# A change to a kernel

A Trainium2 kernel in Tile for eight cores. Each change is traced through the code before it is run; then its result is given, and at the end why.

## The inputs

From the reference program:

~~~python
D_MODEL = 1024
BATCH = 1
SEQ = 512
DEPTH = 2
DA_HEADS = 4
DA_QK_DIM = 64
DA_V_DIM = 2 * DA_QK_DIM
RET_HEADS = 4
RET_QK_DIM = 64
RET_V_DIM = 64
RET_CHUNK = 128
SC_WIDTH = 256
SC_GROUPS = 4
CONV_W = 3
D_FF = 2816
REL_BUCKETS = 32
REL_MAX_DIST = 128
ROPE_THETA = 10000.0
Q_BLOCK = 128
EPS = 1e-6
N_BRANCH = 3
DA_QK_W = DA_HEADS * 2 * DA_QK_DIM
DA_V_W = DA_HEADS * DA_V_DIM
RET_QK_W = RET_HEADS * RET_QK_DIM
RET_V_W = RET_HEADS * RET_V_DIM
IN_SPLITS = (DA_QK_W, DA_QK_W, DA_V_W,
             RET_QK_W, RET_QK_W, RET_V_W, RET_V_W,
             SC_WIDTH, SC_WIDTH, SC_WIDTH,
             N_BRANCH * D_MODEL)
IN_WIDTH = 2 * DA_QK_W + DA_V_W + 2 * RET_QK_W + 2 * RET_V_W + 3 * SC_WIDTH + N_BRANCH * D_MODEL
kernel_name = "hybrid_gated_diffattn_retention_shortconv"
_drawn_inputs = setup_float32
def setup_float32(seed: int = 0) -> dict:
    key = jax.random.key(0)
    ks = jax.random.split(key, 24)
    f32 = jnp.float32
    nrm = lambda k, shape, s: jax.random.normal(k, shape, f32) * s
    gain = lambda k, shape: 1.0 + 0.05 * jax.random.normal(k, shape, f32)
    return {
        "x": nrm(ks[0], (BATCH, SEQ, D_MODEL), 1.0),
        "rel_bias": nrm(ks[1], (REL_BUCKETS, DA_HEADS), 0.5),
        "norm_mix_g": gain(ks[2], (DEPTH, D_MODEL)),
        "w_in": nrm(ks[3], (DEPTH, D_MODEL, IN_WIDTH), D_MODEL ** -0.5),
        "b_gate": nrm(ks[4], (DEPTH, N_BRANCH * D_MODEL), 0.02),
        "da_q_norm_g": gain(ks[5], (DEPTH, DA_QK_DIM)),
        "da_k_norm_g": gain(ks[6], (DEPTH, DA_QK_DIM)),
        "da_lambda": nrm(ks[7], (DEPTH, 4, DA_QK_DIM), 0.1),
        "da_subln_g": gain(ks[8], (DEPTH, DA_V_DIM)),
        "ret_norm_g": gain(ks[9], (DEPTH, RET_V_DIM)),
        "sc_conv_w": nrm(ks[10], (DEPTH, CONV_W, SC_WIDTH), CONV_W ** -0.5),
        "sc_conv_b": nrm(ks[11], (DEPTH, SC_WIDTH), 0.02),
        "w_branch_da": nrm(ks[12], (DEPTH, DA_V_W, D_MODEL), DA_V_W ** -0.5),
        "w_branch_ret": nrm(ks[13], (DEPTH, RET_V_W, D_MODEL), RET_V_W ** -0.5),
        "w_branch_sc": nrm(ks[14], (DEPTH, SC_WIDTH, D_MODEL), SC_WIDTH ** -0.5),
        "w_out": nrm(ks[15], (DEPTH, D_MODEL, D_MODEL), 0.5 * D_MODEL ** -0.5),
        "norm_ffn_g": gain(ks[16], (DEPTH, D_MODEL)),
        "w_ffn_in": nrm(ks[17], (DEPTH, D_MODEL, 2 * D_FF), D_MODEL ** -0.5),
        "ffn_conv_w": nrm(ks[18], (DEPTH, CONV_W, D_FF), CONV_W ** -0.5),
        "ffn_conv_b": nrm(ks[19], (DEPTH, D_FF), 0.02),
        "w_ffn_out": nrm(ks[20], (DEPTH, D_FF, D_MODEL), 0.5 * D_FF ** -0.5),
    }
def setup_float32(seed=0):
    import zlib
    import numpy as np
    out = dict(_drawn_inputs(seed))
    spreads = {}
    factors = {'b_gate': 8.0,
     'da_q_norm_g': 3.538,
     'da_k_norm_g': 3.935,
     'da_subln_g': 3.94,
     'ret_norm_g': 4.405,
     'sc_conv_b': 7.136,
     'ffn_conv_b': 7.273}
    for name, (base, spread) in spreads.items():
        noise = np.random.default_rng([zlib.crc32(name.encode()), seed]).standard_normal(out[name].shape)
        drawn = base * np.exp(spread * noise) if base else spread * noise
        out[name] = __import__('jax').numpy.asarray(drawn.astype(out[name].dtype))
    for name, factor in factors.items():
        out[name] = (out[name] * factor).astype(out[name].dtype)
    return out
def setup_inputs():
    return {k: jnp.asarray(v).astype(jnp.bfloat16) for k, v in setup_float32(0).items()}
~~~

## The kernel

This version passes the check below. Parts that the changes do not touch are left out, as marked.

~~~python
import math
import numpy as np
import ml_dtypes
import concourse.bass as bass
from concourse import mybir
G8 = [list(range(8))]
AF = mybir.ActivationFunctionType
ALU = mybir.AluOpType
AX = mybir.AxisListType
BF = mybir.dt.bfloat16
F32 = mybir.dt.float32
HF = mybir.dt.float16
S, D, FF = 512, 1024, 2816
H = 2
TH = 4 // H
RW = 16 * TH
NG = 128 // RW
CW = D // NG
JB = CW // 128
NS = TH * 128
EW = 128 // NG
VW = 32 // NG
OW = EW + 2 * VW
EPS = 1e-6
PRIO = {
# ... lines 26 to 34 left out
    "rg": ((1.71, 8.1), (0.73, 5.62)),
    "sc": ((9.43, 4.09), (9.43, 4.09)),
    "ffn": ((10.46, 10.26), (10.46, 12.22)),
    "bulk": ((4.13, 7.38), (4.13, 6.83)),
    "gates": ((15.1, 8.74), (10.69, 8.74)),
}
FT = [(0, 128), (128, 128), (256, 96)]
def input_shard_spec():
    c8 = ("core_a", "core_b", "hbm")
    return {
        "rel_bias": (None, ("core_a", "core_b")),
        "sc_conv_w": (None, None, c8),
        "sc_conv_b": (None, c8),
        "ffn_conv_w": (None, None, c8),
        "ffn_conv_b": (None, c8),
        "w_ffn_out": (None, c8, None),
    }
def _bucket(n):
    nf = np.maximum(n, 1).astype(np.float32)
    large = 16 + (np.log(nf / np.float32(16)) / np.float32(math.log(8.0)) * np.float32(16)).astype(np.int32)
    return np.where(n < 16, n, np.minimum(large, 31))
# ... lines 56 to 81 left out
def kernel(tc, ins, outs):
    nc = tc.nc
    P, SP = nc.gpsimd, nc.sync
    class InOrder:
        def __init__(self, engine):
            self.engine, self.last = engine, None
        def __getattr__(self, name):
            f = getattr(self.engine, name)
            if name in ("dma_start", "partition_id"):
                return f
            def call(*args, **kw):
                inst = f(*args, **kw)
                if self.last is not None:
                    tc.add_manual_dep(inst.ins, self.last, mybir.DependencyInfo(mybir.DependencyClass.NoSync, mybir.DependencyReason.DATA), reason="issue order")
                self.last = inst.ins.name
                return inst
            return call
    V, A, T = InOrder(nc.vector), InOrder(nc.scalar), InOrder(nc.tensor)
    pid = SP.partition_id()
    tb = {k: nc.inline_tensor(v, name="tab_" + k) for k, v in _tables().items()}
    scratch = nc.dram_tensor("toep", [128, 640], BF)
    def coll(out, in_, kind, pat, stream, **sizes):
        with tc.collective(replica_groups=G8, shared_outs=[out], sems=1, stream=stream) as cc:
            (recv,) = cc.sems
            inc = cc.remote_dma_broadcast_einops(out, in_, remote_sem=recv, sizes=sizes or None, **{kind: pat})
            cc.wait_inc(recv, inc, acquire=[out])
    from contextlib import ExitStack
    with ExitStack() as es:
        cp = es.enter_context(tc.sbuf_pool(name="const", bufs=1))
# ... lines 111 to 118 left out
        xs = ap_.tile([64, D], BF, name="xs")
# ... lines 120 to 122 left out
        xr = [ap_.tile([128, CW], F32, name=f"xr{hf}") for hf in range(H)]
        idh = cp.tile([128, 128], HF, name="idh")
        A.dma_start(out=idh[:], in_=tb["idh"][:, :])
        vr = cp.tile([32, 128], BF, name="vr")
        A.dma_start(out=vr[0:16, :], in_=ins["norm_mix_g"].rearrange("l (k p) -> (l k) p", p=128))
        A.dma_start(out=vr[16:32, :], in_=ins["norm_ffn_g"].rearrange("l (k p) -> (l k) p", p=128))
        ones = cp.tile([1, 128], BF, name="ones")
        V.memset(ones[:], 1.0)
        mhalf = cp.tile([128, 8], F32, name="mhalf")
        V.memset(mhalf[:], -0.5)
        epsc = cp.tile([128, 1], F32, name="epsc")
        V.memset(epsc[:], EPS)
        warm = cp.tile([1, 1], F32, name="warm")
        A.preload_act_table_set("natural_log_exp_and_others")
        A.activation(warm[:], epsc[0:1, :], AF.Ln)
        idn = cp.tile([128, 128], BF, name="idn")
        V.tensor_copy(idn[:], idh[:])
        sel = cp.tile([128, 128], F32, name="sel")
        gcol = cp.tile([128, 32], F32, name="gcol")
        p_ = pt.tile([128, 512], BF, tag="tr", name="p_")
# ... lines 143 to 145 left out
        cs = cp.tile([128, 4, 128], HF, name="cs")
        dec = cp.tile([128, 512], BF, name="dec")
        qr = cp.tile([4, 64], BF, name="qr")
        scr = cp.tile([8, 32], BF, name="scr")
        fcr = cp.tile([8, 352], BF, name="fcr")
        lam_r = cp.tile([128, 2, 4, 64], BF, name="lam_r")
        bg = cp.tile([1, 2, 3, 128], BF, name="bg")
        gdaf = cp.tile([128, 2, 128], BF, name="gdaf")
        gref = cp.tile([128, 2, 64], BF, name="gref")
        rb = cp.tile([33, 1], BF, name="rb")
        oh = cp.tile([33, 640], BF, name="oh")
        rbb = cp.tile([33, 128], BF, name="rbb")
        tv = cp.tile([128, 640], BF, name="tv")
        Bt = cp.tile([128, 512], BF, name="Bt")
        qcol = cp.tile([64, 4], F32, name="qcol")
        qsc = cp.tile([128, 2], F32, name="qsc")
        sccol = cp.tile([32, 8], F32, name="sccol")
        fcol = cp.tile([128, 3, 8], F32, name="fcol")
        lp = cp.tile([128, 2, 2, 64], F32, name="lp")
        ls = cp.tile([128, 2, 2], F32, name="ls")
        nlam = cp.tile([128, 2], F32, name="nlam")
        gdas = cp.tile([128, 2, EW], F32, name="gdas")
        gres = cp.tile([128, 2, 2, VW], F32, name="gres")
        def consts_dma():
            V.memset(rb[32:33, :], -1e30)
            P.dma_start(out=rb[0:32, :], in_=ins["rel_bias"][:, :])
            P.dma_start(out=oh[:], in_=tb["oh"][:, :])
            P.dma_start(out=cs[:], in_=tb["cs"][:, :, :])
            P.dma_start(out=qr[0:2, :], in_=ins["da_q_norm_g"][:, :])
            P.dma_start(out=qr[2:4, :], in_=ins["da_k_norm_g"][:, :])
            P.dma_start(out=scr[0:6, :], in_=ins["sc_conv_w"].rearrange("l k c -> (l k) c"))
            P.dma_start(out=scr[6:8, :], in_=ins["sc_conv_b"][:, :])
        def consts_attn():
            V.tensor_copy(rbb[:], rb[:, 0:1].to_broadcast([33, 128]))
            pv = pb.tile([128, 2, 512], F32, tag="big", name="pv")
# ... lines 181 to 186 left out
            p_ = pt.tile([128, 512], BF, tag="tr", name="p_")
# ... lines 188 to 191 left out
            p_ = pt.tile([128, 512], BF, tag="tr", name="p_")
            T.transpose(p_[0:32, 0:8], scr[:], idn[0:8, 0:8])
            V.tensor_copy(sccol[:], p_[0:32, 0:8])
        def late_dma():
            SP.dma_start(out=fcr[0:6, :], in_=ins["ffn_conv_w"].rearrange("l k c -> (l k) c"))
            SP.dma_start(out=fcr[6:8, :], in_=ins["ffn_conv_b"][:, :])
            SP.dma_start(out=lam_r[:], in_=ins["da_lambda"].rearrange("l f d -> (l f d)").partition_broadcast(128).rearrange("p (l f d) -> p l f d", l=2, f=4))
            SP.dma_start(out=gdaf[:], in_=ins["da_subln_g"].rearrange("l d -> (l d)").partition_broadcast(128).rearrange("p (l d) -> p l d", l=2))
            SP.dma_start(out=gref[:], in_=ins["ret_norm_g"].rearrange("l d -> (l d)").partition_broadcast(128).rearrange("p (l d) -> p l d", l=2))
            SP.dma_start(out=sel[:], in_=tb["sel"][:, :])
        def consts_late():
            for i, (c0, cn) in enumerate(FT):
                yield "T", 0.1, {"acq": "tr"}
                p_ = pt.tile([128, 512], BF, tag="tr", name="p_")
# ... lines 206 to 222 left out
        gs = [ap_.tile([128, 2 + S], BF, name=f"gs{i}") for i in range(3)]
        for i in range(3):
            V.memset(gs[i][:, 0:2], 0.0)
        cx = ap_.tile([32, 2 + S], F32, name="cx")
        V.memset(cx[:, 0:2], 0.0)
        W = {}
        loads = []
        def load(out, in_, after=None):
            inst = SP.dma_start(out=out, in_=in_)
            if after:
                tc.add_manual_dep(inst.ins, after, mybir.DependencyInfo(mybir.DependencyClass.Sync, mybir.DependencyReason.DATA), reason="exchange first")
            depth = 3 if len(loads) > 23 else 7
            if len(loads) >= depth:
                tc.add_manual_dep(inst.ins, loads[-depth], mybir.DependencyInfo(mybir.DependencyClass.Sync, mybir.DependencyReason.DATA), reason="load depth")
            loads.append(inst.ins.name)
        def load_in(l, part, half=None):
            h = pid // 2
            if part == 0 and not half:
                W["in", l] = wp.tile([128, 8, 928], BF, tag="w_in", name="w_in")
# ... lines 242 to 257 left out
        def load_mid(l, part):
            if part == 0:
                wda = wp.tile([128, NG, D], BF, tag="w_da", name="w_da")
# ... lines 261 to 263 left out
                wre = wp.tile([8 * VW, NG, D], BF, tag="w_re", name="w_re")
# ... lines 265 to 267 left out
                wsc = wp.tile([128, 2, D], BF, tag="w_sc", name="w_sc")
                s = ins["w_branch_sc"][l].rearrange("(r w p) c -> r p w c", r=8, w=2)
                for r in range(8):
                    load(out=wsc[r * 16:(r + 1) * 16], in_=s[r])
                W["da", l], W["re", l], W["sc", l] = wda, wre, wsc
            else:
                wo = wp.tile([128, NG, JB, D], BF, tag="w_o", name="w_o")
# ... lines 275 to 280 left out
        def load_ffn(l):
            wf = wp.tile([128, 8, 704], BF, tag="w_f", name="w_f")
            src = ins["w_ffn_in"][l].rearrange("(k p) c -> p k c", p=128)
            for k in range(0, 8, 4):
                load(out=wf[:, k:k + 4, 0:352], in_=src[:, k:k + 4, bass.ds(pid * 352, 352)])
                load(out=wf[:, k:k + 4, 352:704], in_=src[:, k:k + 4, bass.ds(FF + pid * 352, 352)])
            w2 = wp.tile([128, 3, D], BF, tag="w_f2", name="w_f2")
            for i, (c0, cn) in enumerate(FT):
                load(out=w2[0:cn, i, :], in_=ins["w_ffn_out"][l, c0:c0 + cn, :])
            W["f", l], W["f2", l] = wf, w2
        HOP = {"T": 0.3, "V": 0.2, "A": 0.2, "P": 0.2}
        free = {"T": 0.0, "V": 0.0, "A": 0.0, "P": 0.0}
        slots = {"big": [0.0], "at": [0.0] * 3, "mx": [0.0], "tr": [0.0] * 2}
        done = {}
        tasks = []
        def prio(kind, l, hf):
            return PRIO[kind][l][hf]
        class Task:
            def __init__(self, key, gen, prio, at=0.0):
                self.key, self.gen, self.prio = key, gen, prio
                self.ready, self.engine = at, None
                self.ask = None
                self.step()
            def step(self):
                try:
                    self.ask = next(self.gen)
                except StopIteration:
                    self.ask = None
                    done[self.key] = self.ready
        def spawn(key, gen, prio, at=0.0):
            task = Task(key, gen, prio, at)
            if task.ask is not None:
                tasks.append(task)
            after(key) if task.ask is None else None
            return task
        clock = [0.0]
        TICK = 3.413
        columns = {}
        def pe_time(start, cost):
            now, left = start, cost / 0.5128
            while left > 1e-6:
                k = int(now / TICK)
                rate = 0.5128 if columns.get(k - 1, 0.0) >= 3.06 else 0.8333
                n = min(left, ((k + 1) * TICK - now) / rate + 1e-6)
                columns[k] = columns.get(k, 0.0) + n
                now += n * rate
                left -= n
            return now
        def drive():
            while tasks:
                best = None
                for n, task in enumerate(tasks):
                    ask = task.ask
                    if ask[0] == "W":
                        if any(k not in done for k in ask[1]):
                            continue
                        est = max([task.ready] + [done[k] + ask[2] for k in ask[1]])
                    else:
                        est = task.ready + (HOP[ask[0]] if ask[0] != task.engine else 0.0)
                        est = max(est, free[ask[0]])
                        if len(ask) > 2 and "acq" in ask[2]:
                            have = slots[ask[2]["acq"]]
                            if not have:
                                continue
                            est = max(est, min(have) + HOP["T"])
                    k = (est, task.prio, n)
                    if best is None or k < best[0]:
                        best = (k, task)
                (est, _, _), task = best
                ask = task.ask
                clock[0] = est
                if ask[0] == "W":
                    task.ready, task.engine = est, None
                    task.step()
                else:
                    opt = ask[2] if len(ask) > 2 else {}
                    if "acq" in opt:
                        have = slots[opt["acq"]]
                        have.remove(min(have))
                    end = pe_time(est, ask[1]) if ask[0] == "T" else est + ask[1]
                    free[ask[0]] = end
                    task.ready, task.engine = end, ask[0]
                    if "rel" in opt:
                        slots[opt["rel"]].append(end)
                    task.step()
                if task.ask is None:
                    tasks.remove(task)
                    after(task.key)
        hT = {}
        got = {}
        kv = {}
        frs = {}
        def gather(hf, hs, key):
            ht = ap_.tile([128, 8 * TH, 8, 16], HF, tag=f"hT{key}{hf}", name=f"hT{key}{hf}")
            with tc.collective(replica_groups=G8, shared_outs=[ht[:]], sems=2, stream=f"h{hf}") as cc:
                incs = []
                for recv, m in zip(cc.sems, (0, 4 * TH)):
                    incs.append(cc.remote_dma_broadcast_einops(ht[:, m:m + 4 * TH], hs[:, m:m + 4 * TH], remote_sem=recv, repeat="R p m a -> S p m R a"))
                for recv, inc, m in zip(cc.sems, incs, (0, 4 * TH)):
                    cc.wait_inc(recv, inc, acquire=[ht[:, m:m + 4 * TH]])
            return ht
        def first_norm():
            junk = wk.tile([64, 512], F32, tag="junk0", bufs=1, name="junk0")
            junk2 = wk.tile([64, 512], F32, tag="junk1", bufs=1, name="junk1")
            ss = sm.tile([128, 1], F32, tag="ss", name="ss")
            sv = sm.tile([128, 1], F32, tag="sv", name="sv")
            A.activation(junk[:, 0:512], xs[:, 0:512], AF.Square, scale=1.0 / 32, accum_out=ss[0:64])
            V.scalar_tensor_tensor(junk2[:], xs[:, 512:1024], 1.0 / D, xs[:, 512:1024], ALU.mult, ALU.mult, accum_out=sv[0:64])
            V.tensor_scalar(sv[0:64], sv[0:64], EPS, None, ALU.add)
            rs = sm.tile([128, 1], F32, tag="rs", name="rs")
            A.activation(rs[0:64], ss[0:64], AF.Ln, bias=sv[0:64])
            A.activation(rs[0:64], rs[0:64], AF.Exp, scale=-0.5)
            hb = wk.tile([64, D], HF, tag="hb0", bufs=1, name="hb0")
            A.preload_act_table_set("exp_and_others")
            V.tensor_scalar(hb[:], xs[:], rs[0:64], None, ALU.mult)
            tp = pt.tile([128, 512], HF, tag="tr", name="tp0")
            for j in range(8):
                T.transpose(tp[:, j * 64:(j + 1) * 64], hb[:, j * 128:(j + 1) * 128], idh[0:64, 0:64])
            for hf in range(H):
                if hf:
                    yield
                hs = wk.tile([128, 8, RW], HF, tag="hs", name="hs")
                V.tensor_tensor(
                    hs[:], tp[:].rearrange("p (k w) -> p k w", k=8)[:, :, hf * RW:(hf + 1) * RW],
                    gcol[:, 0:8].unsqueeze(2).to_broadcast([128, 8, RW]), ALU.mult,
                )
                hT["a", 0, hf] = gather(hf, hs[:].rearrange("p k (t a) -> p (k t) a", a=16), "a")
        def norm_and_gather(l, hf, gbase, key):
            x = xr[hf]
            yield "A", 0.4
            junk = wk.tile([128, CW], F32, tag="junk", name="junk")
            ss = sm.tile([128, 1], F32, tag="ss", name="ss")
            A.activation(junk[:], x[:], AF.Square, scale=1.0 / 32, accum_out=ss[:])
            yield "T", 0.25, {"acq": "tr"}
            pm = pt.tile([128, 512], F32, tag="tr", name="pm")
            T.matmul(pm[:, 0:1], lhsT=sel[:], rhs=ss[:], start=True, stop=True)
            yield "V", 0.07, {"rel": "tr"}
            ms = sm.tile([128, 1], F32, tag="ms", name="ms")
            V.tensor_scalar(ms[:], pm[:, 0:1], EPS, None, ALU.add)
            yield "P", 0.5
            rs = sm.tile([128, 1], F32, tag="rs", name="rs")
            P.tensor_tensor(rs[:], ms[:], mhalf[:, 0:1], ALU.pow)
            yield "V", 0.27
            hb = wk.tile([128, CW], HF, tag="hb", name="hb")
            V.tensor_scalar(hb[:], x[:], rs[:], None, ALU.mult)
            yield "T", 0.2, {"acq": "tr"}
            tp = pt.tile([128, 512], HF, tag="tr", name="tp")
            for j in range(JB):
                T.transpose(tp[:, j * 128:(j + 1) * 128], hb[:, j * 128:(j + 1) * 128], idh[:])
            yield "V", 0.34, {"rel": "tr"}
            hs = wk.tile([128, 8, RW], HF, tag="hs", name="hs")
            V.tensor_tensor(
                hs[:].rearrange("p (n j) w -> p j n w", n=NG),
                tp[:, 0:JB * 128].rearrange("p (j n w) -> p j n w", j=JB, n=NG),
                gcol[:, gbase:gbase + 8].rearrange("p (n j) -> p j n", n=NG).unsqueeze(3).to_broadcast([128, JB, NG, RW]),
                ALU.mult,
            )
            hT[key, l, hf] = gather(hf, hs[:].rearrange("p k (t a) -> p (k t) a", a=16), key)
        def h_rhs(ht, k):
            return ht[:, k * TH:(k + 1) * TH].rearrange("p t r a -> p (t r a)")
        def h_lhs(ht, k, t):
            return ht[:, k * TH + t].rearrange("p r a -> p (r a)")
        def bulk(l, hf):
            if l:
                yield "W", [("add", 0, hf)], 2.2
                yield "W", [("add", 0, hf), ("ffn", 0, 1)] + ([("bulk", 1, 0)] if hf else []), 0.0
            elif hf:
                yield "W", [("bulk", 0, 0)], 0.0
            w = W["in", l]
            ht = hT["a", l, hf]
            split = (l, hf) == (0, 1)
            tags = ("mx", "at") if split else ("big", None)
            prs = []
            order = [(t, k) for t in range(TH) for k in range(8)]
            if (l, hf) == (0, 0):
                order.sort(key=lambda tk: tk[1] // 4)
            if 1:
                for t, k in order:
                    if k % 2 == 0:
                        yield "T", 0.46, ({"acq": tags[t]} if k == 0 and tags[t] else {})
                    if (t, k) == (0, 0):
                        if hf == 0:
                            kv["k", l] = ap_.tile([128, S], HF, tag="kT", name="kT")
                            kv["v", l] = ap_.tile([128, 4, 160], BF, tag="vall", name="vall")
                        osd = wk.tile([128, NG, TH, OW], BF, tag="osd", name="osd")
                        got["osd", l, hf] = osd
                        if not split:
                            pr = pb.tile([128, 2, 512], F32, tag="big", name="pr")
                            prs = [(pr[:], 0, "big")]
                    if split and k == 0:
                        pr = (pa if t else px_).tile([128, 1, 512], F32, tag=tags[t], name="pr1")
                        prs.append((pr[:], t, tags[t]))
                    T.matmul(pr[:, 0 if split else t, 0:448], lhsT=h_lhs(ht, k, t), rhs=w[:, k, 0:448], start=k == 0, stop=k == 7)
            spawn(("qk", l, hf), qk_part(l, hf, prs, osd), prio("qk", l, hf), free["T"])
            yield "T", 1.05, {"acq": "at"}
            psc = pa.tile([128, 512], F32, tag="at", name="psc")
            for k in range(8):
                T.matmul(psc[0:96, 0:NS], lhsT=w[:, k, 448:544], rhs=h_rhs(ht, k), start=k == 0, stop=k == 7)
            spawn(("sc", l, hf), sc_part(l, hf, psc), prio("sc", l, hf), free["T"])
        def gates(l, hf):
            yield "W", [("bulk", l, hf)] + ([("gates", l, 0)] if hf else []), 0.0
            if (l, hf) == (0, 0):
                yield "W", [("gate weights",)], 0.0
            w = W["in", l]
            ht = hT["a", l, hf]
            osg = wk.tile([128, NG, TH, 3 * EW], BF, tag="osg", name="osg")
            for t in range(TH):
                for k in range(8):
                    if k % 2 == 0:
                        yield "T", 0.6 if k == 0 else 0.4, ({"acq": "at"} if k == 0 else {})
                    if k == 0:
                        pg = pa.tile([128, 512], F32, tag="at", name="pg")
                        T.matmul(pg[:, 0:384], lhsT=ones[:], rhs=bg[0:1, l].rearrange("p b c -> p (b c)"), start=True, stop=False)
                    T.matmul(pg[:, 0:384], lhsT=h_lhs(ht, k, t), rhs=w[:, k, 544:928], start=False, stop=k == 7)
                spawn(("gate", l, hf, t), gate_part(l, hf, osg, pg, t), prio("gate", l, hf), free["T"])
        def gate_part(l, hf, osg, pg, t):
            yield "A", 0.4, {"rel": "at"}
            A.activation(
                osg[:, :, t, :].rearrange("p n (b c) -> p n b c", b=3),
                pg[:, 0:384].rearrange("p (b n c) -> p n b c", b=3, n=NG), AF.Tanh, scale=0.5,
            )
            if t == TH - 1:
                yield "W", [("gate", l, hf, 0)], 0.0
                org = ap_.tile([128, 8, 3 * EW], BF, tag=f"org{hf}", name=f"org{hf}")
                coll(org[:], osg[:].rearrange("p n t c -> p (n t) c"), "rearrange", "R (S a) m c -> S (m a) R c", f"g{hf}", a=16)
                got["org", l, hf] = org
        def qk_part(l, hf, prs, osd):
            vall = kv["v", l]
            parts = [(pr[:, :, 0:256].rearrange("p t (x c) -> p t x c", x=2), pr, slice(t0, t0 + TH // len(prs))) for pr, t0, _ in prs]
            k_ = len(prs)
            d = lambda full: full / k_ + 0.1 * (k_ > 1)
            sq = wk.tile([128, TH, 2, 64], F32, tag="sq", name="sq")
            for qk, pr, ts in parts:
                yield "A", d(0.27)
                A.activation(sq[:, ts], qk[:, :, :, 0:64], AF.Square, scale=0.125)
            yield "V", 0.4
            ss = sm.tile([128, TH * 2], F32, tag="qss", name="qss")
            V.reduce_sum(ss[:].rearrange("p (t x) -> p t x", x=2), sq[:], axis=AX.X)
            V.tensor_scalar(ss[:], ss[:], EPS, None, ALU.add)
            yield "P", 0.0
            rs = sm.tile([128, TH * 2], F32, tag="qrs", name="qrs")
            P.tensor_tensor(rs[:], ss[:], mhalf[:, 0:TH * 2], ALU.pow)
            rt = wk.tile([128, TH, 32], F32, tag="rt", name="rt")
            for qk, pr, ts in parts:
                yield "A", d(0.32)
                A.copy(vall[:, hf * TH + ts.start:hf * TH + ts.stop, :], pr[:, :, 256:416])
                yield "A", d(0.1)
                A.activation(rt[:, ts], pr[:, :, 416:448], AF.Tanh, scale=0.5)
            qkb = wk.tile([128, TH, 2, 128], HF, tag="qkb", name="qkb")
            ct = cs[:, hf * TH:(hf + 1) * TH, :]
            ra = wk.tile([128, TH, 2, 64], F32, tag="ra", name="ra")
            rb_ = wk.tile([128, TH, 2, 64], F32, tag="rb_", name="rb_")
            for qk, pr, ts in parts:
                n = ts.stop - ts.start
                yield "V", d(0.34)
                V.tensor_tensor(ra[:, ts], qk[:, :, :, 64:128], ct[:, ts, 0:64].unsqueeze(2).to_broadcast([128, n, 2, 64]), ALU.mult)
                yield "V", d(0.4)
                V.tensor_tensor(rb_[:, ts, :, 0:32], qk[:, :, :, 96:128], ct[:, ts, 64:96].unsqueeze(2).to_broadcast([128, n, 2, 32]), ALU.mult)
                V.tensor_tensor(rb_[:, ts, :, 32:64], qk[:, :, :, 64:96], ct[:, ts, 96:128].unsqueeze(2).to_broadcast([128, n, 2, 32]), ALU.mult)
            for qk, pr, ts in parts:
                n = ts.stop - ts.start
                yield "V", d(0.34)
                V.tensor_tensor(
                    qkb[:, ts, :, 0:64], qk[:, :, :, 0:64],
                    rs[:].rearrange("p (t x) -> p t x", x=2)[:, ts].unsqueeze(3).to_broadcast([128, n, 2, 64]), ALU.mult,
                )
            yield "V", 0.34
            V.tensor_tensor(qkb[:, :, :, 64:128], ra[:], rb_[:], ALU.add)
            got["qkb", l, hf] = qkb
            spawn(("rg", l, hf), rg_part(osd, rt, prs), prio("rg", l, hf), free["V"])
        def rg_part(osd, rt, prs):
            for pr, t0, tag in prs:
                yield "V", 0.2 / len(prs), {"rel": tag}
                for t in range(TH // len(prs)):
                    V.scalar_tensor_tensor(
                        osd[:, :, t0 + t, EW + VW:EW + 2 * VW], rt[:, t0 + t, :].rearrange("p (n e) -> p n e", n=NG), 1.0,
                        pr[:, t, 416:448].rearrange("p (n e) -> p n e", n=NG), ALU.add, ALU.mult,
                    )
        def sc_part(l, hf, psc):
            scr3 = [wk.tile([32, NS], F32, tag=f"sc{n}", name=f"sc{n}") for n in range(3)]
            for n in (1, 2, 0):
                yield "A", 0.27, ({} if n else {"rel": "at"})
                A.copy(scr3[n][:], psc[n * 32:(n + 1) * 32, 0:NS])
            yield "V", 0.34
            o0 = hf * NS
            V.tensor_tensor(cx[:, 2 + o0:2 + o0 + NS], scr3[2][:], scr3[1][:], ALU.mult)
            yield "A", 0.27
            sy = wk.tile([32, NS], F32, tag="sy", name="sy")
            wc = lambda k: sccol[:, l * 3 + k:l * 3 + k + 1]
            A.activation(sy[:], cx[:, 2 + o0:2 + o0 + NS], AF.Identity, bias=sccol[:, 6 + l:7 + l], scale=wc(2))
            yield "V", 0.4
            V.scalar_tensor_tensor(sy[:], cx[:, 1 + o0:1 + o0 + NS], wc(1), sy[:], ALU.mult, ALU.add)
            yield "V", 0.4
            V.scalar_tensor_tensor(sy[:], cx[:, o0:o0 + NS], wc(0), sy[:], ALU.mult, ALU.add)
            yield "V", 0.4
            scs = wk.tile([32, 8, RW], BF, tag="scs", name="scs")
            for t in range(TH):
                V.tensor_tensor(
                    scs[:, :, t * 16:(t + 1) * 16],
                    scr3[0][:, t * 128:(t + 1) * 128].rearrange("p (s a) -> p s a", a=16),
                    sy[:, t * 128:(t + 1) * 128].rearrange("p (s a) -> p s a", a=16), ALU.mult,
                )
            scT = ap_.tile([128, 2, RW], BF, tag=f"scT{hf}", name=f"scT{hf}")
            coll(scT[:], scs[:], "rearrange", "R (w p) S c -> S (R p) w c", f"s{hf}", w=2)
            got["scT", l, hf] = scT
        def att(l, hf):
            yield "W", [("qk", l, hf)] + ([("kT", l, 0)] if hf else []), 0.0
            osd, qkb = got["osd", l, hf], got["qkb", l, hf]
            kT, vall = kv["k", l], kv["v", l]
            yield "T", 0.27, {"acq": "tr"}
            tq = pt.tile([128, 512], HF, tag="tr", name="tq")
            for x in range(2):
                for t in range(TH):
                    T.transpose(tq[:, x * NS + t * 128:x * NS + (t + 1) * 128], qkb[:, t, x, :], idh[:])
            yield "V", 0.26
            qT = wk.tile([128, NS], HF, tag="qT", name="qT")
            V.tensor_scalar(qT[:], tq[:, 0:NS], qsc[:, l:l + 1], None, ALU.mult)
            yield "A", 0.26, {"rel": "tr"}
            A.copy(kT[:, hf * NS:(hf + 1) * NS], tq[:, NS:2 * NS])
            done["kT", l, hf] = free["A"]
            rl = sm.tile([128, TH], F32, tag="rl", name="rl")
            po = {}
            for t in range(TH):
                spawn(("soft", l, hf, t), soft(l, hf, t, qT, kT, vall, rl, osd), prio("soft", l, hf), max(free["V"], free["A"]))
            rT = wk.tile([128, 4, NS], BF, tag="rT", name="rT")
            for j in range((hf + 1) * TH):
                t0 = max(0, j - hf * TH)
                n = NS - t0 * 128
                f0 = (hf * TH + t0 - j) * 128
                yield "T", n * 0.00052, {"acq": "at"}
                ps = pa.tile([128, 512], F32, tag="at", name="psr")
                T.matmul(ps[:, 0:n], lhsT=kT[64:128, j * 128:(j + 1) * 128], rhs=qT[64:128, t0 * 128:NS], start=True, stop=True)
                yield "V", 0.34 if n > 128 else 0.2, {"rel": "at"}
                V.tensor_tensor(rT[:, j, t0 * 128:NS], ps[:, 0:n], dec[:, f0:f0 + n], ALU.mult)
            yield "T", 0.1 + 0.1 * hf, {"acq": "at"}
            po = pa.tile([128, TH, 32], F32, tag="at", name="por")
            for t in range(TH):
                i = hf * TH + t
                for j in range(i + 1):
                    T.matmul(po[:, t, :], lhsT=rT[:, j, t * 128:(t + 1) * 128], rhs=vall[:, j, 128:160], start=j == 0, stop=j == i)
            yield "A", 0.15, {"rel": "at"}
            for t in range(TH):
                A.copy(osd[:, :, t, EW:EW + VW], po[:, t, :].rearrange("p (n e) -> p n e", n=NG))
            yield "W", [("soft", l, hf, 0), ("soft", l, hf, 1), ("rg", l, hf)], 0.0
            orx = ap_.tile([128, 8, OW], BF, tag=f"orx{hf}", name=f"orx{hf}")
            coll(orx[:], osd[:].rearrange("p n t c -> p (n t) c"), "rearrange", "R (S a) m c -> S (m a) R c", f"o{hf}", a=16)
            got["orx", l, hf] = orx
        def soft(l, hf, t, qT, kT, vall, rl, osd):
            i = hf * TH + t
            nk = (i + 1) * 128
            yield "T", 0.13 * (i + 1), {"acq": "at"}
            ps = pa.tile([128, 512], F32, tag="at", name="ps")
            T.matmul(ps[:, 0:nk], lhsT=idn[:], rhs=Bt[:, 512 - nk:512], start=True, stop=False)
            T.matmul(ps[:, 0:nk], lhsT=qT[0:64, t * 128:(t + 1) * 128], rhs=kT[0:64, 0:nk], start=False, stop=True)
            yield "V", 0.1 + 0.12 * (i + 1)
            nm = sm.tile([128, 1], F32, tag="nm", bufs=6, name="nm")
            V.tensor_reduce(nm[:], ps[:, 0:nk], axis=AX.X, op=ALU.max, negate=True)
            yield "A", 0.3 + 0.09 * (i + 1), {"rel": "at"}
            pe = wk.tile([128, 512], HF, tag="pe", bufs=4, name="pe")
            A.activation(pe[:, 0:nk], ps[:, 0:nk], AF.Exp, bias=nm[:], accum_out=rl[:, t:t + 1])
            yield "T", 0.07 * (i + 1), {"acq": "tr"}
            tp = pt.tile([128, 512], HF, tag="tr", name="tpe")
            for j in range(i + 1):
                T.transpose(tp[:, j * 128:(j + 1) * 128], pe[:, j * 128:(j + 1) * 128], idh[:])
            e = "V" if t == 0 else "A"
            yield e, 0.08 + 0.09 * (i + 1), {"rel": "tr"}
            pT = wk.tile([128, 512], HF, tag="pT", bufs=4, name="pT")
            if t == 0:
                V.tensor_copy(pT[:, 0:nk], tp[:, 0:nk])
            else:
                A.copy(pT[:, 0:nk], tp[:, 0:nk])
            yield "V", 0.06
            V.reciprocal(rl[:, t:t + 1], rl[:, t:t + 1])
            yield "T", 0.07 * (i + 1), {"acq": "at"}
            po = pa.tile([128, 128], F32, tag="at", name="po")
            for j in range(i + 1):
                T.matmul(po[:], lhsT=pT[:, j * 128:(j + 1) * 128], rhs=vall[:, j, 0:128], start=j == 0, stop=j == i)
            yield "V", 0.14, {"rel": "at"}
            V.tensor_scalar(osd[:, :, t, 0:EW], po[:].rearrange("p (n e) -> p n e", n=NG), rl[:, t:t + 1], None, ALU.mult)
        def mix(l, hf):
            yield "W", [("att", l, hf)], 1.8
            yield "W", [("late",)], 0.0
            orx = got["orx", l, hf]
            yield "A", 0.16
            o5 = orx[:].rearrange("p (h m) c -> p h m c", m=2)
            sr = wk.tile([128, 8, VW], F32, tag="osr", name="osr")
            A.activation(sr[:], orx[:, :, EW:EW + VW], AF.Square, scale=0.125)
            yield "V", 0.27
            a = wk.tile([128, 4, EW], F32, tag="oa", name="oa")
            V.scalar_tensor_tensor(a[:], o5[:, :, 1, 0:EW], nlam[:, l:l + 1], o5[:, :, 0, 0:EW], ALU.mult, ALU.add)
            yield "A", 0.2
            sq = wk.tile([128, 4, EW], F32, tag="osq", name="osq")
            ss = sm.tile([128, 8], F32, tag="oss", name="oss")
# ... lines 674 to 678 left out
            pm = pt.tile([128, 512], F32, tag="tr", name="pm2")
            T.matmul(pm[:, 0:8], lhsT=sel[:], rhs=ss[:], start=True, stop=True)
            yield "V", 0.07, {"rel": "tr"}
            ms = sm.tile([128, 8], F32, tag="oms", name="oms")
            V.tensor_scalar(ms[:], pm[:, 0:8], EPS, None, ALU.add)
            yield "P", 0.0
            rs = sm.tile([128, 8], F32, tag="ors", name="ors")
            P.tensor_tensor(rs[:], ms[:], mhalf[:], ALU.pow)
            powered = free["P"] + 1.65
            yield "V", 0.5
            V.tensor_tensor(a[:], a[:], gdas[:, l, :].unsqueeze(1).to_broadcast([128, 4, EW]), ALU.mult)
            rg = wk.tile([128, 4, 2 * VW], F32, tag="org", name="org")
# ... lines 691 to 694 left out
            V.tensor_tensor(rg[:].rearrange("p h (m c) -> p (h m) c", m=2), rg[:].rearrange("p h (m c) -> p (h m) c", m=2), orx[:, :, EW + VW:EW + 2 * VW], ALU.mult)
            done["pow", l, hf] = powered
            yield "W", [("pow", l, hf)], 0.0
            yield "W", [("sc", l, hf), ("gate", l, hf, 1)], 2.3
            yield "V", 0.34
            an = wk.tile([128, 4, EW], HF, tag="oan", name="oan")
            V.tensor_tensor(an[:], a[:], rs[:, 0:4].unsqueeze(2).to_broadcast([128, 4, EW]), ALU.mult)
            rn = wk.tile([128, 4, 2 * VW], HF, tag="orn", name="orn")
            V.tensor_tensor(rn[:], rg[:], rs[:, 4:8].unsqueeze(2).to_broadcast([128, 4, 2 * VW]), ALU.mult)
            yield "T", 0.2, {"acq": "tr"}
            tp = pt.tile([128, 512], HF, tag="tr", name="tpo")
            T.transpose(tp[:, 0:128], an[:].rearrange("p h e -> p (h e)"), idh[:])
            T.transpose(tp[0:8 * VW, 128:256], rn[:].rearrange("p h e -> p (h e)"), idh[:])
            def wsel(w, k, n):
                return w[:, k, :].rearrange("p (r n c) -> p n r c", n=NG, c=EW)[:, n]
            yield "V", 0.14
            oT = wk.tile([128, 2, 128], HF, tag="oT", name="oT")
            V.tensor_copy(oT[:, 0, :], tp[:, 0:128])
            A.copy(oT[0:8 * VW, 1, :], tp[0:8 * VW, 128:256])
            slots["tr"].append(free["V"])
            free["A"] = max(free["A"], free["V"]) + 0.1
            yield "T", 0.4, {"acq": "tr"}
            scT = got["scT", l, hf]
            z2 = pt.tile([128, 512], F32, tag="tr", name="z2")
            for k in range(2):
                for n in range(NG):
                    T.matmul(z2[n * RW:(n + 1) * RW, 0:CW], lhsT=scT[:, k, :], rhs=wsel(W["sc", l], k, n), start=k == 0, stop=k == 1)
            gt = got["org", l, hf][:].rearrange("p r (b c) -> p r b c", b=3)
            y = [wk.tile([128, CW], HF, tag=f"y{b}", name=f"y{b}") for b in range(3)]
# ... lines 724 to 728 left out
            zz = px_.tile([128, 2, 256], F32, tag="mx", name="zz")
# ... lines 730 to 744 left out
            tp = pt.tile([128, 512], F32, tag="tr", name="tpy")
# ... lines 746 to 749 left out
            yT = wk.tile([128, JB, 128], BF, tag="yT", name="yT")
            V.tensor_copy(yT[:].rearrange("p j w -> p (j w)"), tp[:, 0:JB * 128])
            yield "T", 1.2, {"acq": "mx"}
            px = px_.tile([128, 512], F32, tag="mx", name="px")
# ... lines 754 to 761 left out
            V.scalar_tensor_tensor(xr[hf][:], px[:, 0:CW], 0.5, xr[hf][:], ALU.mult, ALU.add)
            yield from norm_and_gather(l, hf, 16 + l * 8, "b")
        def ffn(l, hf):
            yield "W", [("mix", l, hf)], 2.2
            yield "W", [("gates", l, 1)] + ([("ffn", l, 0)] if hf else []), 0.0
            wf, w2 = W["f", l], W["f2", l]
            ht = hT["b", l, hf]
            aT = wk.tile([128, 3, NS], BF, tag="aT", name="aT")
            for i, (c0, cn) in enumerate(FT):
                gu = []
                for x, base in ((0, 0), (1, 352)):
                    for k in range(8):
                        if k % 4 == 0:
                            yield "T", 0.53, ({"acq": "at"} if k == 0 else {})
                        if k == 0:
                            pu = pa.tile([128, 512], F32, tag="at", name=f"gu{x}")
                            gu.append(pu)
                        T.matmul(pu[0:cn, 0:NS], lhsT=wf[:, k, base + c0:base + c0 + cn], rhs=h_rhs(ht, k), start=k == 0, stop=k == 7)
                    if x == 0:
                        box = {}
                        spawn(("conv", l, hf, i), conv(l, hf, i, gu[0], box), prio("conv", l, hf), free["T"])
                spawn(("act", l, hf, i), swish(l, hf, i, gu[1], box, aT), prio("act", l, hf), free["T"])
            yield "W", [("act", l, hf, 1)], 0.0
            fs = wk.tile([128, NG, TH, CW], BF, tag="fs", name="fs")
            pfs = []
            def out_mm(t, x, i):
                c0, cn = FT[i]
                T.matmul(pfs[t * 2 + x], lhsT=aT[0:cn, i, t * 128:(t + 1) * 128], rhs=w2[0:cn, i, x * 512:(x + 1) * 512], start=i == 0, stop=i == 2)
            for t in range(TH):
                for x in range(2):
                    yield "T", 0.53, {"acq": "at" if t else "big"} if (t or not x) else {}
                    if t == 0 and x == 0:
                        pf = pb.tile([128, 2, 512], F32, tag="big", name="pf")
                        pf0 = pf[:]
                    if t == 1:
                        pf = pa.tile([128, 512], F32, tag="at", name="pfx")
                    pfs.append(pf[:] if t else pf[:, x, :])
                    out_mm(t, x, 0)
                    out_mm(t, x, 1)
            yield "W", [("act", l, hf, 2)], 0.0
            for t in range(TH):
                for x in range(2):
                    yield "T", 0.27
                    out_mm(t, x, 2)
                    if t:
                        spawn(("pf", l, hf, x), evac(fs, pfs[2 + x], x), prio("pf", l, hf), free["T"])
                    elif x:
                        spawn(("pf", l, hf, 2), evac(fs, pf0, 2), prio("pf", l, hf), free["T"])
            yield "W", [("pf", l, hf, x) for x in range(3)], 0.0
            fr = ap_.tile([128, 8, CW], BF, tag=f"fr{hf}", name=f"fr{hf}")
            coll(fr[:], fs[:].rearrange("p n t c -> p (n t) c"), "rearrange", "R (S a) m c -> S (m a) R c", f"f{hf}", a=16)
            frs[hf] = fr
        def evac(fs, pf, x):
            h2 = NG // 2
            if x == 2:
                yield "V", 1.13, {"rel": "big"}
                V.tensor_copy(fs[:, :, 0, :], pf.rearrange("p x (n c) -> p (x n) c", n=h2))
            else:
                yield "A", 0.5, {"rel": "at"}
                A.copy(fs[:, x * h2:(x + 1) * h2, 1, :], pf.rearrange("p (n c) -> p n c", n=h2))
        def conv(l, hf, i, gu, box):
            cn = FT[i][1]
            o0 = hf * NS
            g = gs[i]
            fc = lambda k: fcol[0:cn, i, l * 3 + k:l * 3 + k + 1]
            yield "A", 0.27
            A.copy(g[0:cn, 2 + o0:2 + o0 + NS], gu[0:cn, 0:NS])
            yield "A", 0.4, {"rel": "at"}
            cv = wk.tile([128, NS], F32, tag="cv", name="cv")
            box["cv"] = cv
            A.activation(cv[0:cn, :], gu[0:cn, 0:NS], AF.Identity, bias=fcol[0:cn, i, 6 + l:7 + l], scale=fc(2))
            yield "V", 0.34
            V.scalar_tensor_tensor(cv[0:cn, :], g[0:cn, 1 + o0:1 + o0 + NS], fc(1), cv[0:cn, :], ALU.mult, ALU.add)
            yield "V", 0.34
            V.scalar_tensor_tensor(cv[0:cn, :], g[0:cn, o0:o0 + NS], fc(0), cv[0:cn, :], ALU.mult, ALU.add)
            yield "A", 0.3
            th = wk.tile([128, NS], F32, tag="th", name="th")
            A.activation(th[0:cn, :], cv[0:cn, :], AF.Tanh)
            yield "V", 0.34
            V.scalar_tensor_tensor(th[0:cn, :], th[0:cn, :], 1.0, cv[0:cn, :], ALU.add, ALU.mult)
            box["th"] = th
        def swish(l, hf, i, gu, box, aT):
            cn = FT[i][1]
            yield "W", [("conv", l, hf, i)], 0.0
            yield "V", 0.34, {"rel": "at"}
            V.tensor_tensor(aT[0:cn, i, :], gu[0:cn, 0:NS], box["th"][0:cn, :], ALU.mult)
        def ffn_add(l, hf):
            yield "W", [("ffn", l, hf)], 3.3
            fr = frs[hf]
            yield "T", 1.05, {"acq": "mx"}
            px = px_.tile([128, 512], F32, tag="mx", name="pxf")
            for r in range(8):
                T.matmul(px[:, 0:CW], lhsT=idn[:], rhs=fr[:, r, :], start=r == 0, stop=r == 7)
            yield "V", 0.34, {"rel": "mx"}
            if l == 0:
                V.tensor_tensor(xr[hf][:], px[:, 0:CW], xr[hf][:], ALU.add)
                yield from norm_and_gather(1, hf, 8, "a")
            else:
                final(hf, px)
        o7 = outs[0][0].rearrange("(t p) (n c) -> t p n c", t=4, n=NG)
        def final(hf, px):
            xo = wk.tile([128, CW], BF, tag="xo", name="xo")
            V.tensor_tensor(xo[:], px[:, 0:CW], xr[hf][:], ALU.add)
            fin = ap_.tile([128, 8, CW], BF, tag=f"fr{hf}", name=f"fin{hf}")
            h2 = NG // 2
            with tc.collective(replica_groups=G8, shared_outs=[fin[:]], sems=2, stream=f"f{hf}") as cc:
                incs = []
                for x, recv in enumerate(cc.sems):
                    incs.append(cc.remote_dma_broadcast_einops(
                        fin[:, x * h2 * TH:(x + 1) * h2 * TH], xo[x * 64:(x + 1) * 64], remote_sem=recv, sizes=dict(a=16), repeat="R (m a) c -> S (R a) m c"))
                for x, (recv, inc) in enumerate(zip(cc.sems, incs)):
                    cc.wait_inc(recv, inc, acquire=[fin[:, x * h2 * TH:(x + 1) * h2 * TH]])
            for x in range(2):
                for t in range(TH):
                    (A if t else SP).dma_start(
                        out=o7[hf * TH + t, :, x * h2:(x + 1) * h2],
                        in_=fin[:, x * h2 * TH:(x + 1) * h2 * TH].rearrange("p (n t) c -> t p n c", t=TH)[t],
                    )
        def load_rows():
            for hf in range(H):
                px = px_.tile([128, 512], F32, tag="mx", name="px0")
                for n in range(NG):
                    T.matmul(px[n * RW:(n + 1) * RW, 0:CW], lhsT=idn[0:64, hf * RW:(hf + 1) * RW], rhs=xs[:, n * CW:(n + 1) * CW], start=True, stop=True)
                V.tensor_copy(xr[hf][:], px[:, 0:CW])
        def after(key):
            if key == ("bulk", 0, 0):
                load_mid(0, 0)
                load_mid(0, 1)
                load_ffn(0)
                spawn(("late",), consts_late(), 3.5, 14.0)
            elif key == ("gates", 0, 1):
                load_in(1, 0)
                load_in(1, 1)
            elif key == ("mix", 0, 1):
                load_mid(1, 0)
                load_mid(1, 1)
            elif key == ("ffn", 0, 1):
                load_ffn(1)
        consts_dma()
        load_in(0, 0, 0)
        norm = first_norm()
        next(norm)
        load_in(0, 0, 4)
        SP.dma_start(out=bg[0:1], in_=ins["b_gate"].rearrange("l (b s c) -> s l b c", b=3, s=8)[bass.ds(pid, 1)])
        load_in(0, 1)
        SP.dma_start(out=dec[:], in_=tb["dec"][bass.ds(pid // 2, 1)])
        consts_attn()
        load_rows()
        next(norm, None)
        late_dma()
        for l in range(2):
            for hf in range(H):
                spawn(("bulk", l, hf), bulk(l, hf), prio("bulk", l, hf))
                spawn(("gates", l, hf), gates(l, hf), prio("gates", l, hf))
                spawn(("att", l, hf), att(l, hf), prio("att", l, hf))
                spawn(("mix", l, hf), mix(l, hf), prio("mix", l, hf))
                spawn(("ffn", l, hf), ffn(l, hf), prio("ffn", l, hf))
                spawn(("add", l, hf), ffn_add(l, hf), prio("add", l, hf))
        done["gate weights",] = 11.0
        drive()
~~~

## The check

Each version is built for the chip and then run in the instruction-level simulator with its race detector on. The run must end, and the outputs must be finite and agree with the reference within bounds. A version can fail by a data race, a semaphore race, a deadlock, NaN or inf, wrong values, a read of memory that it has not written, or a refusal by the build. The simulator fills memory that was never written with NaN and refuses most reads of bytes that still belong to an earlier tile. Tile gives a tile its slot at its first write; tiles of one tag take their slots in the order in which the code first writes them, while other ready work may be reordered; a deadlock over slots is found when the kernel is built.

## Change 1, to the kernel above

~~~diff
--- before.py
+++ after.py
@@ -472,6 +472,14 @@
                         prs.append((pr[:], t, tags[t]))
                     T.matmul(pr[:, 0 if split else t, 0:448], lhsT=h_lhs(ht, k, t), rhs=w[:, k, 0:448], start=k == 0, stop=k == 7)
             spawn(("qk", l, hf), qk_part(l, hf, prs, osd), prio("qk", l, hf), free["T"])
+            if (l, hf) == (0, 0):
+                spawn(("psc", 0, 0), psc_part(l, hf), prio("sc", l, hf), free["T"])
+            else:
+                yield from psc_part(l, hf)
+        def psc_part(l, hf):
+            w, ht = W["in", l], hT["a", l, hf]
+            if (l, hf) == (0, 0):
+                yield "W", [("psc weights",)], 0.0
             yield "T", 1.05, {"acq": "at"}
             psc = pa.tile([128, 512], F32, tag="at", name="psc")
             for k in range(8):
@@ -564,6 +572,9 @@
             yield "V", 0.34
             o0 = hf * NS
             V.tensor_tensor(cx[:, 2 + o0:2 + o0 + NS], scr3[2][:], scr3[1][:], ALU.mult)
+            done["cx", l, hf] = free["V"]
+            if hf:
+                yield "W", [("cx", l, 0)], 0.0
             yield "A", 0.27
             sy = wk.tile([32, NS], F32, tag="sy", name="sy")
             wc = lambda k: sccol[:, l * 3 + k:l * 3 + k + 1]
@@ -918,4 +929,5 @@
                 spawn(("ffn", l, hf), ffn(l, hf), prio("ffn", l, hf))
                 spawn(("add", l, hf), ffn_add(l, hf), prio("add", l, hf))
         done["gate weights",] = 11.0
+        done["psc weights",] = 7.0
         drive()
~~~

### Trace

1. Hunks in diff order.
 - `bulk`: for (0,0) the tail becomes its own task `("psc", 0, 0)` at priority 9.43. The other three halves run it through `yield from`.
 - `psc_part`: touches PSUM tag "at", `W["in", l]` columns 448:544 and `hT["a", l, hf]`. It has a new wait on `("psc weights",)` for (0,0).
 - `sc_part`: `done["cx", l, hf]` is set after the `cx` write, and half 1 waits on `("cx", l, 0)`.
 - `done["psc weights",] = 7.0` is set just before `drive()`.
 No tile, shape or pool is added.

2. Names and generators. `psc_part` sets `w, ht = W["in", l], hT["a", l, hf]` at its first step, which for (0,0) is inside `spawn`. `load_in(0, 0, 0)` and `load_in(0, 1)` run earlier, and `hT["a", 0, 0]` is set at `next(norm)`. Part of `load_in` is left out, but the same columns of the same tile are read. `psc` and the spawn of `sc` lie in the moved body. `bulk` still yields, so it remains a generator. The keys are tuples, and `("psc weights",)` is in `done` before the first `drive` trip. `after(("psc", 0, 0))` matches no branch.

3. Does the order really change? Task `bulk(0,0)` costs 8 × 0.46. It begins at 0.3 with rate 0.8333, and tick 0 takes (3.413 − 0.3)/0.8333 = 3.74 columns of 7.18. The remaining 3.44 run at 0.5128, so it ends near 5.18. Next `bulk(0,1)` starts near 5.48. The psc task wakes at 7.0 and asks T at 7.3 or later. At a tie `k = (est, task.prio, n)` prefers 7.38 over 9.43, so `bulk(0,1)` can run through and emit its own `psc` first. The two sc tasks, at 4.09 and 9.43, may therefore come out reversed.

4. Does half 1 then read `cx` before half 0 writes it? With `o0` = 256, half 1 writes columns 258:514 and reads 258:514, then 257:513, then 256:512. Columns 256 and 257 come from half 0's write of 2:258. The first shifted read, at `wc(1)`, follows `yield "W", [("cx", l, 0)], 0.0`. That key is set only after half 0's `V.tensor_tensor(cx[:, 2 + o0:...` has been emitted. The true dependency is thus traced as read after write. Half 0 reads 0:258, disjoint from half 1's write, and columns 0:2 are memset. This closes.

5. Layer 1: does `sc(1,0)` overwrite columns 256 and 257 before `sc(0,1)` reads them? `bulk(1,0)` waits for `("ffn", 0, 1)`, which needs `mix(0,1)`, which waits for `("sc", 0, 1)`. The reads are emitted first. Key `("cx", 1, 0)` is fresh, and `sc(1,0)` is spawned before `bulk(1,1)` starts. Closed.

6. Can the new wait hang `drive`? A waiting `sc(0,1)` has passed n = 0 in `for n in (1, 2, 0)`, whose yield carries `{"rel": "at"}`, so it holds no "at" slot. Then `psc(0,0)` needs T and one of three "at" slots. The holders `soft`, `att` and `gates` give theirs back through A or V, and the slot of `bulk(0,1)` goes back in `rg_part`. None waits on `cx` or on `("sc", 0, 0)` while holding one; `mix` holds none at its sc wait. No cycle.

7. SBUF tags with reversed halves: `sc0` to `sc2`, `sy` and `scs` can each have both halves live. With one buffer, `sc(0,1)` would hold `sc0` while waiting for half 0, which would block. The `wk` buffer count is on a line left out, so it is not established. Overrides `bufs=1` on `junk0` and `bufs=4` on `pe` show that the default is neither value. At two or more, two live tiles fit. `sy` is first written after the wait, and `cx` itself is one persistent tile. No third sc can be live, by step 5.

8. Earlier completion of `bulk(0,0)` issues `load_mid` and `load_ffn` sooner. They go to their own tags on SP, and the depth dependencies point only to earlier loads. Does `load_in(1, ...)` take the `w_in` slot while `psc(0,0)` still has to read? It follows `("gates", 0, 1)`, which waits for `gates(0,0)` at priority 15.1 from 11.0. Psc at 9.43 wins an equal "at" request against either gates half except (0,1) at 8.74. `gates(0,0)` has to acquire "at" at t = 0 and again at t = 1, and psc is served ahead of it. The matmul is emitted in time. `hTa0` is refilled only after `add(0,0)`, behind `mix(0,0)` and `("sc", 0, 0)`.

9. Collectives: `s0` and `s1` have different streams and different outputs `scT0` and `scT1`, and every core emits the same order. `mix` reads `got["scT", l, hf]` after `("sc", l, hf)`. PSUM: the psc group still opens with `start=k == 0` in its own tile. The Trainium skill's PSUM page says that a first matmul clears its whole bank's bits on the 32-partition quadrants that it writes. Bulk tasks may interleave on T, but they write other live tiles, so that open group is not disturbed.

10. The riskiest new access is half 1's read of `cx` columns 256 and 257 after the reorder. It is closed by `yield "W", [("cx", l, 0)], 0.0`. The remaining doubt is the unseen `wk` depth. The forecast is a pass.

Verdict before the run: it passes the check (chance of passing: 88 in 100).

### Result

The version passed the check.

## Why change 1 passed

A near version read memory that it had not written, or went out of bounds:

~~~text
concourse.bass_interp.WorkerFailure: Worker process crashed during simulation: 1 (exit code 1), 2 (exit code 1), 3 (exit code 1), 4 (exit code 1), 5 (exit code 1), 6 (exit code 1), 7 (exit code 1), 8 (exit code 1)
Worker 1 raised RuntimeError: Attempt to read data for sbuf tensor cx_180 (id: 44) accessed memory that's partially uninitialized
(The other workers' errors are in this exception's `raised`, and on stderr.)
~~~

From that version to this one:

~~~diff
--- before.py
+++ after.py
@@ -573,4 +573,7 @@
             o0 = hf * NS
             V.tensor_tensor(cx[:, 2 + o0:2 + o0 + NS], scr3[2][:], scr3[1][:], ALU.mult)
+            done["cx", l, hf] = free["V"]
+            if hf:
+                yield "W", [("cx", l, 0)], 0.0
             yield "A", 0.27
             sy = wk.tile([32, NS], F32, tag="sy", name="sy")
~~~

The rule comes from the code and the message: Tile orders a read only behind writes already emitted, so half 0's write of `cx` must be emitted before half 1's shifted reads. Half 1 has `o0` = 256. It reads columns 257:513 and then 256:512, and columns 256 and 257 come only from half 0's write of 2:258.

In the kernel before the change, `psc` of (0,0) stood inside `bulk`, and `bulk(0,1)` opens with `yield "W", [("bulk", 0, 0)], 0.0`. Half 0 was therefore spawned a whole bulk pass earlier. The change moves that `psc` into a task that wakes at 7.0 with priority 9.43, behind `bulk(0,1)` at 7.38, so the `sc` tasks can come out reversed.

`yield "W", [("cx", l, 0)], 0.0` keeps the reads right, because its key is set only after half 0's `V.tensor_tensor(cx[:, 2 + o0:2 + o0 + NS], ...` is emitted. The near version differs only by that key and that wait, and it stopped on `cx_180` as "partially uninitialized". The message does not name the instruction. It is likely half 1's `wc(1)` read, in which column 257 alone was unwritten.

On a chip. No chip run of this version is shown, and a pass in the simulator leaves that open.

The trace in hindsight. The forecast was right. Step 4 decided it: it found columns 256 and 257 and the wait that guards them, and the near version's message confirms the reversal that step 3 derived. The recount agrees: 3.74 of 7.18 columns in the first tick, 3.44 left, an end near 5.18 and a restart near 5.48. Step 7 rested on the left-out `wk` depth and read the default from the `bufs=` overrides. Its word "show" is too strong, since an override may repeat the default and so only suggests that the default is neither value. The pass settles that doubt for the checker: the build found no deadlock over slots. The part of `load_in` that step 2 could not see gave no failure either.

To carry over. When a task is split off so that two halves may be emitted in the other order, list the columns that one half reads from the other's write. Check that an explicit wait, set after that write is emitted, precedes the first such read.
